# A change to a kernel

A Trainium2 kernel in raw Bass. Each change is traced through the code before it is run; then its result is given, and at the end why.

## The inputs

From the reference program:

~~~python
D_MODEL = 2048
BATCH = 1
SEQ = 512
DEPTH = 1
DEC_BATCH = 8
DEC_SEQ = 1
PAST_LEN = 2048
PAGE_SIZE = 128
N_HEADS = 16
N_KV_HEADS = 2
HEAD_DIM = 64
GROUP = N_HEADS // N_KV_HEADS
ATTN_WIDTH = N_HEADS * HEAD_DIM
KV_WIDTH = N_KV_HEADS * HEAD_DIM
WINDOW = 128
BLOCK = WINDOW
ROPE_THETA = 10000.0
CONV_WIDTH = D_MODEL // 2
CONV_K = 3
D_FF = 5632
PLE_DIM = 256
RMS_EPS = 1e-6
IN_COLS = ATTN_WIDTH + 2 * KV_WIDTH + 3 * CONV_WIDTH + 2 * D_MODEL
kernel_name = "hybrid_swa_sink_shortconv_convffn_step"
_drawn_inputs = setup_inputs
def setup_inputs(seed: int = 0) -> dict:
    key = jax.random.key(seed)
    ks = jax.random.split(key, 26)
    f32 = jnp.float32
    def nrm(k, shape, scale=1.0):
        return jax.random.normal(k, shape, f32) * scale
    def gain(k):
        return 1.0 + 0.05 * jax.random.normal(k, (DEPTH, D_MODEL), f32)
    return {
        "x_prompt": nrm(ks[0], (BATCH, SEQ, D_MODEL)),
        "x_sample": nrm(ks[1], (DEC_BATCH, DEC_SEQ, D_MODEL)),
        "state_attn_k": nrm(ks[2], (DEPTH, DEC_BATCH, WINDOW, N_KV_HEADS, HEAD_DIM)),
        "state_attn_v": nrm(ks[3], (DEPTH, DEC_BATCH, WINDOW, N_KV_HEADS, HEAD_DIM)),
        "state_conv": nrm(ks[4], (DEPTH, DEC_BATCH, CONV_K - 1, CONV_WIDTH)),
        "state_ffn_conv": nrm(ks[5], (DEPTH, DEC_BATCH, CONV_K - 1, D_FF)),
        "p_prompt": nrm(ks[6], (DEPTH, BATCH, SEQ, PLE_DIM)),
        "p_sample": nrm(ks[7], (DEPTH, DEC_BATCH, DEC_SEQ, PLE_DIM)),
        "norm_mix_pre": gain(ks[8]),
        "norm_mix_post": gain(ks[9]),
        "norm_ffn_pre": gain(ks[10]),
        "norm_ffn_post": gain(ks[11]),
        "w_in": nrm(ks[12], (DEPTH, D_MODEL, IN_COLS), D_MODEL ** -0.5),
        "attn_sinks": nrm(ks[13], (DEPTH, N_HEADS), 0.5),
        "conv_w": nrm(ks[14], (DEPTH, CONV_K, CONV_WIDTH), CONV_K ** -0.5),
        "w_attn_branch": nrm(ks[15], (DEPTH, ATTN_WIDTH, D_MODEL), ATTN_WIDTH ** -0.5),
        "w_conv_branch": nrm(ks[16], (DEPTH, CONV_WIDTH, D_MODEL), CONV_WIDTH ** -0.5),
        "b_gate": nrm(ks[17], (DEPTH, 2, D_MODEL), 0.02),
        "w_o": nrm(ks[18], (DEPTH, D_MODEL, D_MODEL), D_MODEL ** -0.5),
        "w_ffn_up": nrm(ks[19], (DEPTH, D_MODEL, 2 * D_FF), D_MODEL ** -0.5),
        "ffn_conv_w": nrm(ks[20], (DEPTH, CONV_K, D_FF), CONV_K ** -0.5),
        "ffn_conv_b": nrm(ks[21], (DEPTH, D_FF), 0.02),
        "w_ffn_down": nrm(ks[22], (DEPTH, D_FF, D_MODEL), D_FF ** -0.5),
        "w_ple": nrm(ks[23], (DEPTH, PLE_DIM, D_MODEL), PLE_DIM ** -0.5),
        "w_ple_gate": nrm(ks[24], (DEPTH, D_MODEL, D_MODEL), D_MODEL ** -0.5),
    }
def setup_inputs(seed=0):
    import zlib
    import numpy as np
    out = dict(_drawn_inputs(seed))
    spreads = {}
    factors = {'attn_sinks': 8.0, 'b_gate': 8.0, 'ffn_conv_b': 5.062}
    for name, (base, spread) in spreads.items():
        noise = np.random.default_rng([zlib.crc32(name.encode()), seed]).standard_normal(out[name].shape)
        drawn = base * np.exp(spread * noise) if base else spread * noise
        out[name] = __import__('jax').numpy.asarray(drawn.astype(out[name].dtype))
    for name, factor in factors.items():
        out[name] = (out[name] * factor).astype(out[name].dtype)
    return out
~~~

## The kernel

This version passes the check below. Parts that the changes do not touch are left out, as marked.

~~~python
from contextlib import ExitStack
import concourse.bass as bass
from concourse import mybir
import numpy as np
P = 128
D = 2048
KD = D // P
TP, TS = 512, 8
T = TP + TS
HALF = T // 2
HD, NH, NKV, GRP = 64, 16, 2, 8
KA = NH * HD // P
# ... lines 13 to 16 left out
BLK = 128
# ... lines 18 to 20 left out
KH = 8
U_Q, U_CONV, U_SIG = 2, 6, 18
U_O, N_O = 32, KD // 2
U_UP = U_O + KD // 2
U_DOWN = U_UP + KF
DOWN_NK = (8, 8, 6)
U_GATE = U_DOWN + 8 * 3
U_END = U_GATE + KD // 2
SETS = ((0, U_O, 8), (U_O, 8, 8), (U_UP, KF, 8),
        (U_DOWN, 8, 8), (U_DOWN + 8, 8, 8), (U_DOWN + 16, 8, 6), (U_GATE, 8, 8))
NBR = 2 * KD
PLAIN = (0, U_UP, U_GATE)
# ... lines 33 to 50 left out
def h_of(u, j, h=0):
    return 14 * u + 2 * j + h + (2 * NBR if u >= U_O else 0) + (NPH if u >= U_UP else 0)
# ... lines 53 to 62 left out
def build(nc, sstream, x_in, p_in, chan_in, sinkp_in, sinks_in, cstate_in, fstate_in,
# ... lines 64 to 67 left out
    with ExitStack() as ctx:
# ... lines 69 to 152 left out
        before = sub("before", [P, BLK])
# ... lines 154 to 174 left out
        pl_sb = [sub(f"pl_sb{i}", [P, 2, T]) for i in range(2)]
        xx_sb = [sub(f"xx_sb{i}", [P, 2, T]) for i in range(2)]
# ... lines 177 to 208 left out
        pair = [ctx.enter_context(nc.psum_tensor(f"pair{i}", [P, 2, 512], f32)) for i in range(4)]
# ... lines 210 to 236 left out
        S_GATE = len(SETS) - 1
# ... lines 238 to 289 left out
        def f_tile(t):
            c = min(t // 16, 2)
            upper, k = divmod(t - 16 * c, DOWN_NK[c])
# ... lines 293 to 309 left out
        def slot_free(eng, s, j):
            if s == 1 and j == 6:
                eng.wait_ge(v_used, BR_H + 2 * NBR)
            elif s:
                before = HOLDS[s - 1].index(HOLDS[s][j])
                eng.wait_ge(v_used, h_of(SETS[s][0] - 1, before, 1) + 1)
        def sem(name):
            return ctx.enter_context(nc.semaphore(name))
# ... lines 318 to 385 left out
        v_used = sem("v_used")
# ... lines 387 to 395 left out
        c11_out = sem("c11_out")
        c12_out = sem("c12_out")
        c21_out = sem("c21_out")
        c22_out = sem("c22_out")
# ... lines 400 to 404 left out
        h2_rdy = sem("h2_rdy")
# ... lines 406 to 421 left out
        pl_in = [sem(f"pl_in{i}") for i in range(2)]
        xx_in = [sem(f"xx_in{i}") for i in range(2)]
        sig_ready = sem("sig_ready")
        gated = sem("gated")
        x_out = sem("x_out")
# ... lines 427 to 431 left out
        def _(sp):
            def load(r, parts=(2, 0, 1, 3)):
                nk = DOWN_NK[2] if r_of(U_DOWN + 16) <= r < r_of(U_GATE) else KH
                for q in parts:
# ... lines 436 to 441 left out
                    elif r >= 2:
                        w, j = unit_of(r - 2), (5, 5, 4, 6)[q]
                        if w in PLAIN:
                            sp.wait_ge(v_used, h_of(w, 0) + (6, 14, 6, 14)[q])
                        elif in_fp32(w, j):
                            sp.wait_ge(v_used, h_of(w, j, 1) + 1)
# ... lines 448 to 451 left out
            def kv_piece(q, a, b, done):
                c = slice(a % KH * P, (a % KH + b - a) * P)
                sp.dma_start(s_raw[0][q][:, c], sstream[0, q, :, c]).then_inc(done, 16)
# ... lines 455 to 462 left out
            for dst, src in ((ident[:, :], ident_in),
# ... lines 464 to 466 left out
                sp.dma_start(dst, src).then_inc(tab_ready, 16)
            load(2)
            for dst, src in ((kold_out, kstate_in), (vold_out, vstate_in),
                             (cold_out, cst1_in), (fold_out, fst1_in)):
                sp.dma_start(dst, src).then_inc(copy_done, 16)
# ... lines 472 to 500 left out
            sp.wait_ge(v_used, h_of(u, 1, 1) + 1)
# ... lines 502 to 507 left out
            sp.wait_ge(v_used, h_of(u, 6, 1) + 1)
# ... lines 509 to 519 left out
            def product_done(u, j):
                sp.wait_ge(v_used, h_of(u, j, 1) + 1)
            PIECES = (("11", 0, 0), ("12", 0, 1), ("21", 1, 0), ("22", 1, 1))
            def x_piece(u, dram, n, slot):
                name, upper, half = PIECES[n]
# ... lines 525 to 533 left out
            def f_store(t):
                def forms(a):
                    return f_scr[a:a + 2, :, row, :].rearrange("n p t -> p n t")
                upper, k, row = f_tile(t)
# ... lines 538 to 610 left out
            def gate_in(i):
                if i == 0:
                    sp.wait_ge(v_used, h_of(U_GATE - 1, 6, 1) + 1)
                if i == 1:
                    sp.wait_ge(v_used, h_of(U_GATE + 1, 5, 1) + 1)
                    sp.wait_ge(o_rdy, 14 * S_GATE + 2 * low_order(S_GATE).index(5) + 2)
                    sp.wait_ge(t4_done, 2 * of_form(S_GATE) + 2)
# ... lines 618 to 621 left out
                sp.dma_start((pl_sb[i % 2] if i else pl_first)[:, :, :], ple_scr[:, 2 * i:2 * i + 2, :])\
                  .then_inc(pl_in[i % 2], 16)
                if i >= 3:
                    sp.wait_ge(x_out, 2 * i - 2)
                if i:
                    sp.dma_start(xx_sb[i % 2][:, :, :], x2_scr[:, 2 * i:2 * i + 2, :])\
                      .then_inc(xx_in[i % 2], 16)
            def gate_store(i):
                for n in range(2):
                    sp.wait_ge(x_out, 2 * i + n + 1)
# ... lines 632 to 656 left out
        def _(pe):
# ... lines 658 to 765 left out
            def bank_of(j, parity):
                a, b = banks[(parity, 3, parity, 2, parity, 3, parity)[j]]
                return pair[a][:, b, 0:HALF]
            def banks_free(s, u, j, parity):
                copies = 1 - earlier(u, s)
                if j == 0 and not (isinstance(u, int) and u < 2):
                    pe.wait_ge(c21_out, u - 1)
                if j == 1 and not (isinstance(u, int) and u == 0):
                    pe.wait_ge(c12_out, u)
                if j == 2:
                    pe.wait_ge(r1_out, u + copies)
                if j == 3 and not (isinstance(u, int) and u == 0):
                    pe.wait_ge(c11_out, u)
                if j == 4:
                    pe.wait_ge(r2_out, u + copies)
                if j == 5:
# ... lines 782 to 789 stand in the diff
                pe.wait_ge(sq_ready, KD + n + 1)
                for h in range(2):
                    mm = pe.matmul(pair[2][:, h, 0:HALF], ones[:, :],
                                   sq_x[n % 7][:, h * HALF:(h + 1) * HALF],
                                   start=n == 0, stop=False, skip_group_check=True)
                mm.then_inc(xsq_summed, 1)
            def rest_of_sum():
                pe.wait_ge(sq_added, KD - 1 + KD - 7)
                for h in range(2):
                    mm = pe.matmul(pair[2][:, h, 0:HALF], ones[:, :],
                                   sq_sum[:, h * HALF:(h + 1) * HALF],
                                   start=False, stop=True, skip_group_check=True)
                mm.then_inc(sum_ready, 1)
# ... lines 803 to 808 stand in the diff
                for k in range(nk * 2):
                    pe.wait_ge((h_rdy, None, u_rdy, None, None, None, xn_rdy)[s],
# ... lines 811 to 817 stand in the diff
                        for h in range(2):
                            src = (y_sb[:, k, h * HALF:(h + 1) * HALF] if s == S_GATE
                                   else x_half(k, h))
                            a, b = outs[h]
                            mm = pe.matmul(pair[a][:, b, 0:HALF],
                                           s_raw[r % 2][q][:, k % KH * P:(k % KH + 1) * P], src,
                                           start=k == 0, stop=k == nk * 2 - 1, skip_group_check=True)
                    if k >= 2:
                        mm.then_inc(v_used, 1)
                    if k in also:
                        also[k]()
            def raw_product(s, u, j, parity):
# ... lines 830 to 835 left out
                for h in range(2):
                    if j in (0, 3, 6):
                        pe.wait_ge(s_rdy[r % 2][{0: 0, 3: 1, 6: 3}[j]], need)
                    elif j == 1:
                        sum_ready_1(pe, u, h)
                    else:
                        pe.wait_ge({2: s2_done, 4: s3_done, 5: s4_done}[j],
# ... lines 843 to 848 stand in the diff
                    w = w_src(u, j, h)
                    for kk in range(kh):
                        k = h * kh + kk
                        if s == 1 and is_first(u) and j in (0, 3, 5):
# ... lines 853 to 856 left out
                    mm.then_inc(v_used, 1)
            def first_unit(s):
                if SETS[s][0] in PLAIN:
# ... lines 860 to 870 left out
            def split_product(s, u, j, parity, weights):
# ... lines 872 to 876 left out
                for h in range(2):
# ... lines 878 to 880 left out
                    for kk in range(kh):
                        k = h * kh + kk
                        for n, (wt, r) in enumerate(((v_hi, hi), (v_hi, lo), (v_lo, hi))):
# ... lines 884 to 887 left out
                    mm.then_inc(v_used, 1)
            def unit(s, u, parity, also={}):
                u0 = SETS[s][0]
                late = s_of(u0 + 2, 0) - 14 * (u0 + 2)
                if -1 in also:
                    also[-1]()
                for j in range(7):
                    split_product(s, u, j, parity,
                                  lambda h: (14 * u + (2 * j + h + late + 1),
                                             (14 * parity + 2 * j + h + late) % 4))
# ... lines 898 to 916 left out
            def ple_tile(t):
# ... lines 918 to 920 left out
                if t == 1:
                    pe.wait_ge(c11_out, U_UP)
                    pe.wait_ge(c12_out, U_UP)
# ... lines 924 to 937 left out
                mm.then_inc(v_used if t % 2 else ple_done, 1)
# ... lines 939 to 942 left out
            def branch_step(m, p, n):
# ... lines 944 to 951 left out
                for h in range(2):
# ... lines 953 to 965 left out
                    mm.then_inc(v_used, 1)
# ... lines 967 to 992 left out
        def _(act):
# ... lines 994 to 1022 left out
            def v_high(n):
                if n >= len(SPLIT):
                    return
                if n >= 4:
                    act.wait_ge(v_used, used_by(n - 4) + 1)
# ... lines 1028 to 1038 left out
            def o_high(s, j):
                u0 = SETS[s][0]
                if s == 1:
                    act.wait_ge(v_used, BR_H + (NBR if j < 4 else 2 * NBR))
                elif s == 2 and j == 0:
                    act.wait_ge(v_used, PLE_H + NPH)
                elif s:
                    act.wait_ge(v_used, h_of(u0 - 1, j, 1) + 1)
# ... lines 1047 to 1050 left out
                if s == S_GATE and j == 6:
                    act.wait_ge(y_stored[0], 32)
                for h in range(2):
                    if 3 <= s <= 5:
                        act.wait_ge(op_in[j], 16 * (s - 2 + (j < 4)))
                    elif j in (1, 2, 4, 6):
                        act.wait_ge({1: t1_done, 2: t2_done, 4: t3_done, 6: t4_done}[j],
                                    2 * of_form(s) + h + 1)
                    else:
                        act.wait_ge((h_rdy, merged_ready, h2_rdy, None, None, None, xn_rdy)[s],
                                    (KD if s == S_GATE else 0) + (4 * h + 4 if j == 0 else KH + 4 * h + 4))
                    nc.scalar.activation(o_hi[j][:, halves(s, h), :], raw_of(s, j)[:, halves(s, h), :],
                                         ACT.Copy).then_inc(o_hi_rdy, 1)
            def copied(u, j, dst, done):
                act.wait_ge(v_used, h_of(u, j, 1) + 1)
                a, b = ((0, u % 2), (1, 1), (0, u % 2))[j]
                nc.scalar.activation(dst, pair[a][:, b, 0:HALF], ACT.Copy).then_inc(done, 1)
# ... lines 1068 to 1081 left out
            def early_unit(s, evac):
# ... lines 1083 to 1092 left out
                for n in range(4):
                    v_high(nxt + n)
                evac(u, 9)
                o_high(s, 5)
                evac(u, 11)
# ... lines 1098 to 1108 stand in the diff
                    o_high(s, j)
            def second_unit(s, evac):
                u = SETS[s][0] + 1
                nxt = s_of(u + 1, 0)
                for i in range(14):
# ... lines 1114 to 1119 left out
                    elif u - 1 in PLAIN:
                        if i == 1:
                            o_high(s, 5)
                        if u < U_GATE and i == 3:
# ... lines 1124 to 1126 left out
            def unit(u, evac, ahead=14):
                n = s_of(u, 0)
                for i in range(14):
# ... lines 1130 to 1132 left out
                    if u == U_GATE + 2 and i == 2:
                        o_high(S_GATE, 6)
            def by(s, evac, first=None, last=14):
# ... lines 1136 to 1139 left out
                else:
                    if u0 not in PLAIN:
# ... lines 1142 to 1145 left out
            def y_square(u, m):
# ... lines 1147 to 1150 left out
                act.wait_ge((c11_out, c22_out, c12_out, c21_out)[m], u + 1)
# ... lines 1152 to 1231 left out
            def h_evac(u, i):
                d, k = d_h[u % 2], kind(u)
                late = 7 if u == 1 else 0
# ... lines 1235 to 1265 left out
            def br_high(n, k):
                act.wait_ge(br_in[k // 2], 16 * n + 16)
                if n:
                    act.wait_ge(v_used, h_of(U_O - 1, 6, 1) + 1)
                nc.scalar.activation(br_hi(n, k), br_raw[n][:, k, :], ACT.Copy)\
                  .then_inc(br_hi_rdy, 1)
            for k in range(KA):
                if k == 0:
                    act.wait_ge(v_used, h_of(U_O - 1, 3, 1) + 1)
# ... lines 1275 to 1290 left out
            def ple_evac(t):
                if t % 2 == 0:
                    act.wait_ge(ple_done, t // 2 + 1)
                else:
                    act.wait_ge(v_used, PLE_H + t // 2 + 1)
                if t < 4:
                    act.wait_ge(v_used, h_of(U_UP - 1, 6, 1) + 1)
                nc.scalar.activation(two(ple_sb[:, t, :]), both((3, 1, 0)[t % 3]), ACT.Copy)\
                  .then_inc(ple_free, 1)
            def square_x(n):
                act.wait_ge(xn_rdy, n + 1)
                if n == 0:
                    act.wait_ge(v_used, h_of(U_UP - 1, 6, 1) + 1)
# ... lines 1304 to 1319 left out
            for n in range(11):
                for t in tiles_before.get(n, ()):
# ... lines 1322 to 1341 left out
            def tap(t):
                u = U_UP + t
                act.wait_ge(c11_out, u + 1)
                act.wait_ge(c12_out, u + 1)
# ... lines 1346 to 1349 left out
            def up_evac(u, i):
                t = u - U_UP
                z = fzb[u % 2]
                late = 6 if t == 1 else 0
                if i == late and t:
                    tap(t - 1)
                if i == (0 if is_first(u) else 1):
                    if t >= 2:
                        act.wait_ge(fconv_ready, t - 1)
                    copied(u, 0, z[:, 2:2 + HALF], r1_out)
                if i == 3:
# ... lines 1361 to 1367 stand in the diff
            act.wait_ge(x_stored[2], 16)
            act.wait_ge(x_stored[3], 16)
            act.wait_ge(x_stored[0], 16)
            plain_unit(2, fzb[0][:, 2:2 + HALF], fzb[0][:, 2 + HALF:2 + T], g_half[0][:, :],
                       f_low[:, 0, 0, :])
# ... lines 1373 to 1384 left out
            y_square(U_GATE - 1, 3)
            half_root(1, 0)
            warm(ACT.Sigmoid, 5)
            def d_of(u):
                return d_first if u == U_GATE else d_sb[u % 2]
            def sigmoid(u, n):
                act.wait_ge(c11_out if n == 0 else c22_out, u + 1)
                act.wait_ge(c12_out if n == 0 else c21_out, u + 1)
                d = d_of(u)
                nc.scalar.activation(d[:, n, :], d[:, n, :], ACT.Sigmoid).then_inc(sig_ready, 1)
            def gate_evac(u, i):
                g = u - U_GATE
                d = d_of(u)
                late = 3 if g == 1 else 0
                if i == late and g:
                    sigmoid(u - 1, 0)
                if i == 1 + late and g:
                    sigmoid(u - 1, 1)
                if i == (0 if is_first(u) else 1):
                    if g == 1:
                        act.wait_ge(x2_stored[0], 16)
                        act.wait_ge(o_rdy, 14 * S_GATE + 2)
                        act.wait_ge(t3_done, 2 * of_form(S_GATE) + 2)
                    if g == 2:
                        act.wait_ge(x_out, 2)
# ... lines 1410 to 1413 left out
                    copied(u, 1, d[:, 1, HALF:T], r5_out)
                if i == 5:
                    copied(u, 2, d[:, 0, HALF:T], r2_out)
            act.wait_ge(v_used, h_of(U_GATE - 1, 6, 1) + 1)
# ... lines 1418 to 1425 stand in the diff
                k = 0
                def done(self, ins):
                    ins.then_inc(dve_step, 1)
                    self.k += 1
                def wait(self):
                    dve.wait_ge(dve_step, self.k)
            st = Steps()
            def invert(roots):
                dve.wait_ge(root_rdy, roots)
                st.done(dve.reciprocal(rstd[:, :], rstd[:, :]))
            def half_invert(roots, h):
                dve.wait_ge(root_rdy, roots)
                half = rstd[:, h * HALF:(h + 1) * HALF]
                st.done(dve.reciprocal(half, half))
            for k in range(1, KD):
                dve.wait_ge(sq_ready, k + 1)
                if k == 1:
                    ins = dve.tensor_tensor(sqacc1[:, :], sq_a[0][:, :], sq_a[1][:, :], ALU.add)
                else:
                    dve.wait_ge(sq_added, k - 1)
                    ins = dve.tensor_tensor(sqacc1[:, :], sqacc1[:, :], sq_a[k % 2][:, :], ALU.add)
                ins.then_inc(sq_added, 1)
            invert(1)
            def h_row(k):
                dve.wait_ge(kv_used, k + 1)
                dve.tensor_tensor(x_tile(k), x_tile(k), two(rstd[:, :]), ALU.mult).then_inc(h_rdy, 1)
            def states():
                dve.wait_ge(tab_ready, 16 * 7)
                for nb, wcol, state, dst in ((KA, C_CONVW, cst_sb, cs_s), (KF, C_FCONVW, fst_sb, fs_s)):
                    if nb == KF:
                        dve.wait_ge(state_done, 1)
                    for j, o_ in ((0, dst), (1, cst_tmp)):
                        st.done(dve.tensor_tensor(
                            o_[:, 0:nb, :], state[:, :, :, j],
                            chan[:, wcol + nb * j:wcol + nb * (j + 1)].unsqueeze(2)
                            .to_broadcast([P, nb, TS]), ALU.mult))
                    st.wait()
                    dve.tensor_tensor(dst[:, 0:nb, :], dst[:, 0:nb, :], cst_tmp[:, 0:nb, :],
                                      ALU.add).then_inc(state_done, 1)
            def kv_evac(n):
                dve.wait_ge(kv_used, KD)
                dve.tensor_tensor(two((k_in, vT_sb)[n][:, :]), both(2 + n), two(rstd[:, :]), ALU.mult)\
                   .then_inc(kv_out, 1)
            def sine(r):
# ... lines 1470 to 1472 left out
                dve.tensor_tensor(rope_s[r % 2][:, :], rope_s[r % 2][:, :], sin[:, :], ALU.mult)\
                   .then_inc(rope_sin, 1)
            def cosine(r):
                src = d_h[(U_Q + r // 2) % 2][:, r % 2, :] if r < KA else k_in[:, :]
                dve.wait_ge(rope_in[r % 2], 64 * (r // 2 + 1))
                dve.tensor_tensor(src, src, cos[:, :], ALU.mult).then_inc(rope_cos, 1)
            def turn_q(r):
                src = d_h[(U_Q + r // 2) % 2][:, r % 2, :] if r < KA else k_in[:, :]
                dst = src if r < KA else kT_sb[:, BLK:BLK + T]
                dve.wait_ge(rope_cos, r + 1)
                dve.wait_ge(rope_sin, r + 1)
                dve.tensor_tensor(dst, src, rope_s[r % 2][:, :], ALU.add).then_inc(rope_done, 1)
# ... lines 1485 to 1498 left out
            def sample_max():
# ... lines 1500 to 1505 left out
                st.wait()
                dve.wait_ge(sample_act, 2)
                st.done(dve.tensor_reduce(sm[:, 0, :], ss_sb[:, :, :], AX.X, ALU.max))
                st.wait()
                st.done(dve.tensor_scalar(sm[:, 0, :], sm[:, 0, :], sinks[0:SR, :], None, ALU.max))
                st.wait()
# ... lines 1512 to 1515 left out
            def sample_prob():
                dve.wait_ge(sample_act, 4)
                st.done(dve.tensor_reduce(sm[:, 3, :], ss_sb[:, :, :], AX.X, ALU.add))
                st.wait()
                st.done(dve.tensor_tensor(sm[:, 3, :], sm[:, 3, :], sm[:, 2, :], ALU.add))
                st.wait()
                st.done(dve.reciprocal(sm[:, 4, :], sm[:, 3, :]))
                st.wait()
# ... lines 1524 to 1542 left out
            def shifts(n):
# ... lines 1544 to 1548 left out
                st.wait()
                st.done(dve.scalar_tensor_tensor(out=small[:, 0, 0:4], in0=small[:, 0, 0:4], scalar=SCALE,
                                                 in1=sk, op0=ALU.mult, op1=ALU.max))
                st.wait()
                st.done(dve.tensor_scalar(small[:, 1, 0:4], small[:, 0, 0:4], -1.0, None, ALU.mult))
                st.wait()
                dve.tensor_tensor(small[:, 2, 0:4], sk, small[:, 0, 0:4], ALU.subtract)\
                   .then_inc(m_ready, 1)
            def probabilities(n):
# ... lines 1558 to 1560 left out
                st.wait()
                st.done(dve.reciprocal(small[:, 5, 0:4], small[:, 3, 0:4]))
                st.wait()
                dve.tensor_tensor(s_sb[:, :, :], s_sb[:, :, :],
                                  small[:, 5, 0:4].unsqueeze(2).to_broadcast([P, 4, BLK]),
                                  ALU.mult).then_inc(prob_ready, 1)
            def turned(n):
# ... lines 1568 to 1570 left out
                for j in range(2):
                    dve.tensor_tensor(pT_sb[:, j, :, :], bank[3].rearrange("p (h s) -> p h s", h=4),
                                      half_of[:, j, :].unsqueeze(1).to_broadcast([P, 4, BLK]),
                                      ALU.mult).then_inc(pT_out, 1)
            def z_of(m):
                return d_h[(U_CONV + 3 * m + 1) % 2]
            def conv_z(m, n):
# ... lines 1578 to 1581 left out
                dve.tensor_tensor(z, z, d_h[(u + 1) % 2][:, n, :], ALU.mult).then_inc(z_rdy, 1)
# ... lines 1583 to 1594 left out
            def conv_tap0(m, n):
                j = 2 * m + n
                z, c = z_of(m)[:, n, :], cv[n]
                st.wait()
                dve.scalar_tensor_tensor(out=c[:, 2:TP], in0=z[:, 0:TP - 2], scalar=conv_w(0, j),
                                         in1=c[:, 2:TP], op0=ALU.mult, op1=ALU.add).then_inc(cv_rdy, 1)
            def conv_b(m, n):
# ... lines 1602 to 1606 left out
                dve.tensor_tensor(d, d, cv[n][:, :], ALU.mult).then_inc(b_rdy, 1)
# ... lines 1608 to 1611 left out
            def v_low(n):
# ... lines 1613 to 1618 left out
                if SPLIT[n][0] == "br":
                    ins = dve.scalar_tensor_tensor(out=v_lo[:, n % 4, 0:width], in0=src, scalar=0.5,
                                                   in1=high, op0=ALU.mult, op1=ALU.subtract)
                else:
                    ins = dve.tensor_tensor(v_lo[:, n % 4, 0:width], src, high, ALU.subtract)
# ... lines 1624 to 1630 left out
            def s1(u, h):
# ... lines 1632 to 1634 left out
                if u:
                    last = h if nk_of(u) == nk_of(u - 1) else 1
                    if is_second(u - 1) or is_first(u - 1) and u - 1 not in PLAIN:
                        dve.wait_ge(v_used, h_of(u - 1, 1, last) + 1)
# ... lines 1639 to 1650 left out
            def s2(u, h):
                if u >= U_END:
                    return
                if in_fp32(u, 0):
                    dve.wait_ge(v_used, h_of(u, 0, h) + 1)
# ... lines 1656 to 1658 left out
            def s4(u, h):
                loaded(u, 1)
                if in_fp32(u, 3):
                    dve.wait_ge(v_used, h_of(u, 3, h) + 1)
# ... lines 1663 to 1665 left out
            def rows_done(u, k):
                dve.wait_ge(v_used, h_of(u, 0) + max(k - 1, 1))
# ... lines 1668 to 1693 left out
            def o_low(s, j):
                if s == S_GATE and j == 5:
                    slot_free(dve, s, 5)
                for h in range(2):
                    if s < S_GATE or j not in (0, 3, 5):
                        u = SETS[s][0]
                        dve.wait_ge(v_used, h_of(u + 1 if in_fp32(u + 1, j) else u, j, h) + 1)
                    dve.wait_ge(o_hi_rdy, 14 * s + 2 * j + h + 1)
                    k = halves(s, h)
                    dve.tensor_tensor(lo_of(s, j)[:, k, :], raw_of(s, j)[:, k, :],
                                      o_hi[j][:, k, :].bitcast(f32), ALU.subtract).then_inc(o_rdy, 1)
# ... lines 1705 to 1707 left out
            def produced(u, j):
                dve.wait_ge(v_used, h_of(u, j, 1) + 1)
# ... lines 1710 to 1731 left out
            def h2_row(k):
                rows_done(U_UP, k)
                dve.tensor_tensor(x_tile(k), x_tile(k), two(rstd[:, :]), ALU.mult).then_inc(h2_rdy, 1)
# ... lines 1735 to 1762 left out
            def plain_unit(s):
                u = SETS[s][0]
                if s == 2:
                    for k in range(KH):
                        h2_row(k)
                    dve.wait_ge(h2_rdy, KH)
# ... lines 1769 to 1771 left out
                if s == 2:
                    for k in range(KH, KD):
                        h2_row(k)
                        if k == KH + 5:
                            dve.wait_ge(h2_rdy, KH + 4)
# ... lines 1777 to 1779 left out
                    dve.wait_ge(h2_rdy, KD)
# ... lines 1781 to 1787 left out
                if s == S_GATE:
                    o_low(s, 0)
            def second_unit(s, evac):
                u = SETS[s][0] + 1
                nxt = s_of(u + 1, 0)
                lows = {1: 3, 3: 1, 4: 5, 5: 2, 9: 4} if s == S_GATE else {2 * j + 1: j for j in range(6)}
                if s == 2:
                    lows = {1: 0, 3: 1, 5: 2, 13: 3}
                for i in range(14):
# ... lines 1797 to 1810 left out
                    if i in lows and i < 13:
                        o_low(s, lows[i])
# ... lines 1813 to 1816 left out
                    if i in lows and i == 13:
                        o_low(s, lows[i])
                evac(u, 13)
            def unit(u, evac, last):
# ... lines 1821 to 1826 left out
                for i in range(14):
                    if i in first:
                        evac(u, i)
                    if (u, i // 2, i % 2) in place and s_of(u, i // 2, i % 2) + 4 < n + ahead:
                        v_low(s_of(u, i // 2, i % 2) + 4)
                    if is_second(u) and i == 1:
# ... lines 1833 to 1840 stand in the diff
                        s4(u, i - 4)
                    if i in (8, 9) and u != U_O - 1 and u + 1 not in PLAIN:
                        s1(u + 1, i - 8)
                    if i in (10, 11) and u != U_O - 1 and u + 1 not in PLAIN:
                        s3(u + 1, i - 10)
# ... lines 1846 to 1849 left out
            def by(s, evac, first=None):
# ... lines 1851 to 1854 left out
                else:
                    if u0 in PLAIN:
# ... lines 1857 to 1862 left out
            def sums(u, i, d11, d12, d22):
                if i == 7:
                    produced(u, 3)
                    dve.wait_ge(r1_out, u + 1 - earlier(u))
                    dve.tensor_tensor(d11, y_bank, d11, ALU.add).then_inc(c11_out, 1)
                if i == 9:
                    produced(u, 4)
                    dve.wait_ge(r5_out, u + 1 - earlier(u))
                    dve.tensor_tensor(d22, x_bank(u), d22, ALU.add).then_inc(c22_out, 1)
                if i == 11:
                    produced(u, 5)
                    dve.wait_ge(r2_out, u + 1 - earlier(u))
                    dve.tensor_tensor(d12, z_bank, d12, ALU.add).then_inc(c12_out, 1)
            def add_square(u, m):
# ... lines 1877 to 1880 left out
                dve.tensor_tensor(sq_acc[:, half, :], sq_acc[:, half, :], sq_h[:, n % 2, :], ALU.add)\
                   .then_inc(sq_h_added, 1)
            def y_evac(adds, squares=False):
                def evac(u, i):
                    n = (u - U_O) if u < U_UP else (u - U_DOWN) % 8
                    ta, tb = y_sb[:, 2 * n, :], y_sb[:, 2 * n + 1, :]
                    d11, d12, d21, d22 = ta[:, 0:HALF], ta[:, HALF:T], tb[:, 0:HALF], tb[:, HALF:T]
                    if adds and i == 1:
                        produced(u, 0)
                        dve.tensor_tensor(d11, x_bank(u), d11, ALU.add).then_inc(r1_out, 1)
                    if adds and i == (2 if is_first(u) else 3):
                        produced(u, 1)
                        dve.tensor_tensor(d22, z_bank, d22, ALU.add).then_inc(r5_out, 1)
                    if adds and i == 5:
                        produced(u, 2)
                        dve.tensor_tensor(d12, x_bank(u), d12, ALU.add).then_inc(r2_out, 1)
# ... lines 1897 to 1908 left out
                    if i == 13:
                        produced(u, 6)
                        if adds:
                            dve.tensor_tensor(d21, x_bank(u), d21, ALU.add).then_inc(c21_out, 1)
# ... lines 1913 to 1994 left out
            st.wait()
# ... lines 1996 to 1999 left out
            def branch(m):
                dve.wait_ge(v_used, BR_H + 2 * m + 2)
# ... lines 2002 to 2004 left out
                if m < KD:
                    if m == 0:
                        dve.wait_ge(v_used, h_of(U_O - 1, 6, 1) + 1)
                    dve.scalar_tensor_tensor(out=row, in0=g, scalar=1.0, in1=both(2 + m % 2),
                                             op0=ALU.add, op1=ALU.mult).then_inc(br_free, 1)
                else:
                    if m > KD:
                        dve.wait_ge(merged_ready, t)
                    dve.scalar_tensor_tensor(out=two(ma_sb[:, :]), in0=g, scalar=1.0, in1=both(2 + m % 2),
                                             op0=ALU.add, op1=ALU.mult).then_inc(br_free, 1)
                    dve.wait_ge(br_free, m + 1)
                    dve.tensor_tensor(row, row, two(ma_sb[:, :]), ALU.add).then_inc(merged_ready, 1)
# ... lines 2017 to 2041 left out
            def new_x(gain, turn, after={}):
                def product(k):
                    dve.scalar_tensor_tensor(out=y_sb[:, k, :], in0=y_sb[:, k, :],
                                             scalar=chan[:, gain + k:gain + k + 1], in1=rstd[:, :],
                                             op0=ALU.mult, op1=ALU.mult).then_inc(xu_rdy, 1)
                def add(k):
# ... lines 2048 to 2064 left out
            st.wait()
            new_x(C_MIXPOST, 0, {2: lambda: v_low(PLE_S + 4), 4: lambda: v_low(PLE_S + 5),
                                 6: lambda: v_low(PLE_S + 6), 8: lambda: v_low(PLE_S + 7)})
            def late_row(n):
                dve.wait_ge(xn_rdy, n + 1)
                dve.tensor_scalar(x_tile(n), two(y_sb[:, n, :]), chan[:, C_FFNPRE + n:C_FFNPRE + n + 1],
                                  None, ALU.mult).then_inc(u_late, 1)
            def square_add(i):
# ... lines 2073 to 2081 left out
                dve.tensor_tensor(to, a, b, ALU.add).then_inc(sq_added, 1)
# ... lines 2083 to 2087 left out
            st.wait()
            def conv(t, step):
# ... lines 2090 to 2093 left out
                if step == 0:
                    if t == 0:
                        dve.wait_ge(u_late, 3)
                    dve.wait_ge(c11_out, U_UP + t + 1)
                    dve.wait_ge(c12_out, U_UP + t + 1)
# ... lines 2099 to 2104 left out
                if step == 1:
                    dve.wait_ge(conv_tap, t + 1)
                    dve.scalar_tensor_tensor(out=fcv[:, 0:TP], in0=z[:, 1:TP + 1], scalar=w(1),
                                             in1=fcv[:, 0:TP], op0=ALU.mult, op1=ALU.add)\
                       .then_inc(conv_step, 1)
                if step == 2:
                    dve.wait_ge(conv_step, 2 * t + 2)
                    dve.scalar_tensor_tensor(out=fcv[:, 0:TP], in0=z[:, 2:TP + 2], scalar=w(2),
                                             in1=fcv[:, 0:TP], op0=ALU.mult, op1=ALU.add)\
                       .then_inc(fconv_ready, 1)
            def f_out(t):
# ... lines 2116 to 2121 left out
                if t == 0:
                    st.done(dve.tensor_tensor(ge[:, :], ge[:, :], rstd[:, :], ALU.mult))
                    st.wait()
                upper, k, _ = f_tile(t)
# ... lines 2126 to 2128 left out
                elif uppers(t):
                    dve.wait_ge(up_stored, 48 * uppers(t))
                dst = fo if upper else f_low[:, k, :, :]
                if t:
                    dve.tensor_tensor(dst[:, 0, :], ge[:, 0:HALF], x_bank(u), ALU.mult)\
                       .then_inc(c21_out, 1)
                else:
                    dve.tensor_tensor(dst[:, 0, :], ge[:, 0:HALF], dst[:, 0, :], ALU.mult)\
                       .then_inc(f_first, 1)
                dve.wait_ge(c22_out, u + 1)
                dve.tensor_tensor(dst[:, 1, :], ge[:, HALF:T], g_half[t % 2][:, :], ALU.mult)\
                   .then_inc(f_ready, 1)
            def form(t, j):
                upper, k, _ = f_tile(t)
                if not upper:
# ... lines 2144 to 2156 left out
                       .then_inc(forms_rdy, 1)
                if j == 4:
                    dve.wait_ge(low_stored, 16 * lowers(t))
                    dve.tensor_tensor(b11, f_diff[:, 0, :], b11, ALU.subtract).then_inc(forms_rdy, 1)
# ... lines 2161 to 2167 stand in the diff
                    dve.wait_ge(c12_out, U_UP + 1)
                    dve.tensor_tensor(first, first, rstd[:, :], ALU.mult).then_inc(u_late, 1)
                if t == 1:
# ... lines 2171 to 2177 stand in the diff
                if t != 1:
                    sums(u, i, z[:, 2:2 + HALF], z[:, 2 + HALF:2 + T], g_half[u % 2][:, :])
            dve.wait_ge(pool_set, 7)
            by(2, up_evac)
# ... lines 2182 to 2195 left out
            st.wait()
            new_x(C_FFNPOST, 1)
            dve.wait_ge(xn_rdy, 2 * KD)
            def d_of(u):
                return d_first if u == U_GATE else d_sb[u % 2]
            def gate_mul(u, n):
                i = u - U_GATE
                d, pl = d_of(u), pl_sb[u % 2] if i else pl_first
                dve.wait_ge(sig_ready, 2 * i + n + 1)
                dve.wait_ge(pl_in[i % 2], 16 * (i // 2 + 1))
                dve.tensor_tensor(d[:, n, :], d[:, n, :], pl[:, n, :], ALU.mult).then_inc(gated, 1)
            def gate_add(u, n):
                i = u - U_GATE
                d = d_of(u)
                if i:
                    dve.wait_ge(xx_in[i % 2], 16 * ((i + 1) // 2))
                xx = xx_sb[u % 2][:, n, :] if i else y_sb[:, n, :]
                dve.wait_ge(gated, 2 * i + n + 1)
                dve.tensor_tensor(d[:, n, :], d[:, n, :], xx, ALU.add).then_inc(x_out, 1)
            def gate_evac(u, i):
                d = d_of(u)
                if u > U_GATE:
                    muls, adds = ((6, 7), (10, 11)) if u == U_GATE + 1 else ((1, 2), (3, 6))
                    if i in muls:
                        gate_mul(u - 1, muls.index(i))
# ... lines 2221 to 2233 stand in the diff
            pool.memset(eps, EPS).then_inc(pool_set, 1)
            pool.memset(kT_sb[:, 0:BLK], 0.0).then_inc(pool_set, 1)
            pool.memset(v_tok[:, 0, :], 0.0).then_inc(pool_set, 1)
            pool.wait_ge(h_rdy, KD)
# ... lines 2238 to 2240 left out
            def half_turn(r):
                u = U_Q + r // 2
                if r < KA:
                    for n in ((c11_out, c12_out), (c22_out, c21_out))[r % 2]:
# ... lines 2245 to 2285 left out
            def add_first_sum(u):
# ... lines 2287 to 2290 left out
                if in_fp32(w, 1):
                    pool.wait_ge(v_used, h_of(w, 1, 1) + 1)
# ... lines 2293 to 2299 left out
                pool.dma_start(s_one[:, 0:n], sstream[r_of(u), 3, :, 0:n], accum_op=ALU.add).then_inc(s1_dma, 16)
# ... lines 2301 to 2314 left out
def kernel(**inputs):
# ... lines 2316 to 2337 left out
    lower, upper = range(KH), range(KH, 2 * KH)
# ... lines 2339 to 2389 left out
    outs = dict(y=(KD, P, T), kT=(P, BLK + TS), vT=(P, BLK + TS), ctail=(P, KA, TS + 2),
# ... lines 2391 to 2418 left out
~~~

## The check

Each version is built for the chip and then run in the instruction-level simulator with its race detector on. The run must end, and the outputs must be finite and agree with the reference within bounds. A version can fail by a data race, a semaphore race, a deadlock, NaN or inf, wrong values, a read of memory that it has not written, or a refusal by the build. The simulator fills memory that was never written with NaN and refuses most reads of bytes that still belong to an earlier tile.

## Change 1, to the kernel above

~~~diff
--- before.py
+++ after.py
@@ -782,8 +782,10 @@
                     pe.wait_ge(r5_out, u + copies)
                 if j == 6:
                     pe.wait_ge(c22_out, u + 1)
-                if isinstance(u, int) and u - 1 in PLAIN and j in (0, 3):
-                    pe.wait_ge(c11_out if j == 0 else c22_out, u)
+                if isinstance(u, int) and u - 1 in PLAIN and j == 3:
+                    pe.wait_ge(c22_out, u)
+                if isinstance(u, int) and u == 1 and j == 0:
+                    pe.wait_ge(c11_out, u)
             def x_sum(n):
                 if n == 0:
                     pe.wait_ge(root_rdy, 3)
@@ -803,6 +805,7 @@
             def plain_unit(s, also={}):
                 u, _, nk = SETS[s]
                 r = r_of(u)
+                upper = ((3, 0) if u else (0, 1), (1, 1))
                 if u:
                     for e in (c11_out, c12_out, c22_out, c21_out):
                         pe.wait_ge(e, u)
@@ -811,7 +814,7 @@
                                (KD if s == S_GATE else 0) + (min(k + 1, KD - 2) if s == 2 else k + 1))
                     if s == 2 and k >= KD - 2:
                         pe.wait_ge(u_late, k - KD + 3)
-                    for n, outs in enumerate((((0, 1), (1, 1)), ((0, 0), (1, 0)))):
+                    for n, outs in enumerate((upper, ((0, 0), (1, 0)))):
                         q = 2 * n + k // KH
                         if k % KH == 0:
                             pe.wait_ge(s_rdy[r % 2][q], 16 * (r // 2 + 1))
@@ -843,6 +846,8 @@
                                    2 * (u - earlier(u)) + h + 1)
                     if 3 <= s <= 5:
                         pe.wait_ge(op_in[j], 16 * (s - 2 + (j < 4)))
+                    elif s == 2 and j in (0, 3, 5):
+                        pe.wait_ge(h2_rdy, KD if j else KH)
                     elif j in (1, 2, 4, 6):
                         pe.wait_ge({1: t1_done, 2: t2_done, 4: t3_done, 6: t4_done}[j],
                                    2 * of_form(s) + h + 1)
@@ -1098,11 +1103,11 @@
                 o_high(s, 6)
             def plain_unit(s, d11, d12, d22, d21):
                 u = SETS[s][0]
-                early = 1 if s == 2 else 5
+                early = {0: 5, 2: 1, S_GATE: 3}[s]
                 for j in range(early):
                     o_high(s, j)
                 act.wait_ge(v_used, h_of(u, 6, 1) + 1)
-                for dst, (a, b), done in ((d11, (0, 1), c11_out), (d12, (1, 1), c12_out),
+                for dst, (a, b), done in ((d11, (3, 0) if u else (0, 1), c11_out), (d12, (1, 1), c12_out),
                                           (d22, (1, 0), c22_out), (d21, (0, 0), c21_out)):
                     nc.scalar.activation(dst, pair[a][:, b, 0:HALF], ACT.Copy).then_inc(done, 1)
                 for j in range(early, 2 if s == 2 else 5):
@@ -1361,7 +1366,7 @@
                     if t >= 2:
                         act.wait_ge(f_ready, t - 1)
                     copied(u, 1, g_half[u % 2][:, :], r5_out)
-                if i == 4 + late and t:
+                if i == (12 if t == 2 else 4 + late) and t:
                     gelu(t - 1)
                 if i == 5:
                     copied(u, 2, z[:, 2 + HALF:2 + T], r2_out)
@@ -1418,8 +1423,16 @@
             d = d_first
             plain_unit(S_GATE, d[:, 0, 0:HALF], d[:, 0, HALF:T], d[:, 1, HALF:T], d[:, 1, 0:HALF])
             by(S_GATE, gate_evac)
-            sigmoid(U_END - 1, 0)
-            sigmoid(U_END - 1, 1)
+            def last_sigmoids():
+                u = U_END - 1
+                d = d_of(u)
+                act.wait_ge(c22_out, u + 1)
+                nc.scalar.activation(d[:, 1, HALF:T], d[:, 1, HALF:T], ACT.Sigmoid).then_inc(sig_ready, 1)
+                sigmoid(u, 0)
+                act.wait_ge(v_used, h_of(u, 6, 1) + 1)
+                nc.scalar.activation(d[:, 1, 0:HALF], pair[0][:, u % 2, 0:HALF], ACT.Sigmoid)\
+                  .then_inc(sig_ready, 1)
+            last_sigmoids()
         @block.vector
         def _(dve):
             class Steps:
@@ -1833,8 +1846,8 @@
                         o_low(set_of(u), 4)
                     if is_second(u) and i == 13:
                         o_low(set_of(u), 5)
-                    if u == U_UP + 2 and i in (1, 3, 5):
-                        o_low(2, 4 + i // 2)
+                    if u == U_UP + 2 and i in (2, 6, 8):
+                        o_low(2, {2: 4, 6: 5, 8: 6}[i])
                     elif is_second(u - 1) and u != U_UP + 2 and i == (5 if u > U_GATE else 1):
                         o_low(set_of(u), 6)
                     if i in (4, 5):
@@ -2161,7 +2174,7 @@
             def up_evac(u, i):
                 t = u - U_UP
                 z = fzb[u % 2]
-                late = 7 if t == 1 else 0
+                late = {1: 7, 2: 9}.get(t, 0)
                 if t == 1 and i == 5:
                     first = fzb[0][:, 2:2 + T]
                     dve.wait_ge(c11_out, U_UP + 1)
@@ -2171,7 +2184,7 @@
                     sums(u, i, z[:, 2:2 + HALF], z[:, 2 + HALF:2 + T], g_half[u % 2][:, :])
                 if t and late <= i <= late + 2:
                     conv(t - 1, i - late)
-                if t and i == (11 if t == 1 else 6):
+                if t and i == {1: 11, 2: 13}.get(t, 6):
                     f_out(t - 1)
                 if t and i in (5, 7, 8, 9):
                     form(t - 1, {5: 1, 7: 2, 8: 6, 9: 4}[i])
@@ -2221,13 +2234,30 @@
                     if i in adds:
                         gate_add(u - 1, adds.index(i))
                 sums(u, i, d[:, 0, 0:HALF], d[:, 0, HALF:T], d[:, 1, HALF:T])
-                if i == 13:
+                if i == 13 and u < U_END - 1:
                     produced(u, 6)
                     dve.tensor_copy(d[:, 1, 0:HALF], x_bank(u)).then_inc(c21_out, 1)
             by(S_GATE, gate_evac)
-            for n in range(2):
-                gate_mul(U_END - 1, n)
-                gate_add(U_END - 1, n)
+            def last_half(a, b, sigmoids):
+                u = U_END - 1
+                d, pl, xx = d_of(u)[:, 1, a:b], pl_sb[u % 2][:, 1, a:b], xx_sb[u % 2][:, 1, a:b]
+                dve.wait_ge(sig_ready, sigmoids)
+                st.done(dve.tensor_tensor(d, d, pl, ALU.mult))
+                st.wait()
+                return dve.tensor_tensor(d, d, xx, ALU.add)
+            def last_rows():
+                u = U_END - 1
+                i = u - U_GATE
+                dve.wait_ge(pl_in[i % 2], 16 * (i // 2 + 1))
+                dve.wait_ge(xx_in[i % 2], 16 * ((i + 1) // 2))
+                st.done(last_half(HALF, T, 2 * i + 1))
+                d = d_of(u)[:, 0, :]
+                dve.wait_ge(sig_ready, 2 * i + 2)
+                st.done(dve.tensor_tensor(d, d, pl_sb[u % 2][:, 0, :], ALU.mult))
+                st.wait()
+                dve.tensor_tensor(d, d, xx_sb[u % 2][:, 0, :], ALU.add).then_inc(x_out, 1)
+                last_half(0, HALF, 2 * i + 3).then_inc(x_out, 1)
+            last_rows()
         @block.gpsimd
         def _(pool):
             pool.memset(ones[:, :], 1.0).then_inc(pool_set, 1)
~~~

### Trace

1. The diff, in order.
- `banks_free`: the wait on `c11_out` for j=0 stays only for u=1; `c22_out` stays for j=3.
- PE `plain_unit`: the first output moves from PSUM (0,1) to (3,0) when u>0.
- `raw_product`: s=2 with j in (0,3,5) now waits on `h2_rdy`.
- ACT `plain_unit`: `early` becomes 3 for the gate set; the d11 copy reads (3,0).
- ACT `up_evac`: `gelu(1)` moves from i=4 to i=12 of t=2.
- ACT tail: `last_sigmoids` makes three pieces, the third read straight from PSUM.
- DVE `unit`: `o_low(2,4..6)` moves to i=2,6,8.
- DVE `up_evac`: `conv(1)` goes to i=9..11 and `f_out(1)` to i=13.
- DVE tail: the last `c21_out` copy is gone; `last_rows` replaces the multiplies and adds.

2. Unit numbers: U_O=32, KF=44, U_UP=40, U_DOWN=84, U_GATE=108, U_END=116. The plain units are 0, 40 and 108. `copied` gives product 0 the bank (0, u%2), so units 41 and 109 start in (0,1).

3. Is (0,1) free for product 0 of unit 41 without the c11 wait? Unit 40 now writes (3,0), (1,1), (0,0) and (1,0), never (0,1). Its predecessor 39 used (0,1), and plain's `pe.wait_ge(e, u)` over all four c semaphores at 40 covers that. Unit 109 follows in the same way from 107, with waits at 108. Unit 1 keeps its wait, because u=0 still uses (0,1). Products 1 and 3 keep `c12_out` and `c11_out`/`c22_out`. Nothing collides.

4. Did the removed wait also order the operand? Before, c11 of unit 40 came after ACT's `o_high(2,0)`, which waits for `h2_rdy` 8. Product 0 of unit 41 reads x rows that `h2_row` rewrites in place. The new line `pe.wait_ge(h2_rdy, KD if j else KH)` gives 8 for j=0 and 16 for j=3,5. By `o_high`, j=0 takes rows 0..7 and the others rows 8..15; `h2_rdy` rises once per row in order. For the gate set, plain already waited for every `xn_rdy` row. That replaces the ordering. No new cycle appears: row 15's own wait is only on v_used of unit 40, and the old c11 needed `h2_rdy` 8 too.

5. Who else uses (3,0)? Branch steps use `both(2 + m % 2)`, long before unit 40. `ple_evac` reads pair `(3,1,0)[t % 3]`, so with the 16 tiles t=15 reads pair 3. Plain unit 40 has no `ple_free` wait of its own. The old banks already needed tiles 13 (pair 1) and 14 (pair 0) evacuated, so some ordering exists in the omitted PE and ACT lines. Whether it reaches tile 15 is not printed. `x_sum` writes pair 2. At the gate set, any sum in pair 3 must be read by ACT before rstd, and xn_rdy follows rstd. So the printed lines show no collision, but tile 15 stays an unseen point.

6. ACT copy side: PE and ACT both use `(3, 0) if u else (0, 1)`. The copy waits for `h_of(u,6,1)+1`. For the gate set o_high 0..2 run first, then the copies, then 3 and 4. The o_hi_rdy order by j is unchanged. The plain matmuls need no o_hi, so no cycle.

7. Unit 42 (t=2). DVE: conv(1) at 9,10,11; f_out(1) at 13. ACT: gelu(1) at 12 needs fconv_ready 2 from DVE i=11; f_out(1) at 13 needs the gelu. ACT i=3 needs `f_ready` 1, given at t=1, i=11. At t=3 ACT i=1 needs fconv_ready 2 and i=3 needs f_ready 2, both issued in unit 42. PE unit 43, j=0, waits for c21_out 42, which f_out(1) gives; f_out(1) does not depend on unit 43. Order holds.

8. Does `tap(1)` at ACT i=0 wait for conv step 0, now at i=9? That would stop r1_out, needed by DVE i=7. The printed part of tap waits on c11_out and c12_out for itself. Step 1 waits on conv_tap and step 2 on both conv_step increments, which fits a tap independent of step 0. The rest of tap is omitted, so no cycle is shown.

9. Data lifetimes there. f_out(1) reads x_bank(41)=(0,1) while PE unit 42 uses (0,0), so there is no bank overlap on that access. g_half[1] is rewritten at t=3 only after f_ready 2. fcv is rewritten at t=3, after f_out(1) has followed gelu(1). fzb[1] is held by fconv_ready 2. form(1,·) at i=5..9 precedes f_out(1), but f_tile(1) gives upper=0 and form applies only to upper tiles. Closed.

10. o_low(2,4) at i=2, (2,5) at 6 and (2,6) at 8, against PE products at i=8, 10 and 12. DVE i=7 waits product 3 and i=9 waits product 4; each low part is issued before the wait that would need its product. The order of o_rdy counts is still 4,5,6.

11. Tail counts. i=7; sig_ready is 14 after unit 114. The three sigmoids make 15, 16, 17, in order row 1 upper half, row 0, row 1 lower half. DVE waits for 15, 16, 17 in that order. pl_in[1] waits for 64 and xx_in[1] for 64, as the old formulas give. The third sigmoid waits for the final v_used and reads (0, 115%2)=(0,1), the bank DVE copied before. ScalarE may read PSUM, as the Trainium skill's PSUM page states.

12. Is row 1 whole at x_out 16? Its upper add increments dve_step through `st.done`. The next `st.wait()` and the one inside the last half cover that. Row 0's add gives x_out 15, the last add 16, matching `2 * i + n + 1`. Each mul→add pair has st.wait between, which the VectorE page requires for a same-engine read after write. The missing last c21_out and gated increments have no printed waiter: sigmoid(u,1) and gate_add are not called for unit 115.

13. Weighing: no printed line yields a fault. The riskiest new access is plain unit 40 writing (3,0) after PLE tile 15, whose closing line is among the omitted ones; next is tap against the later conv. The riskiest access that printed lines do close is product 0 of unit 41 reading rows, closed by the h2_rdy wait. The forecast is a pass, with a data race as the main alternative.

Verdict before the run: it passes the check (chance of passing: 75 in 100).

### Result

The version passed the check. It also gave the right result on a Trainium2 chip.

## Why change 1 passed

A near version failed with a data race:

~~~text
RaceCondition: Single-core race (core 0)
READ(raw4_60) without proper synchronization with prior op WRITE(raw4_60) which is DVE instruction #1558, but this READ is only synchronized with DVE instructions through #1556.
Prior Instruction I-23424 : DVE TensorTensor wait:S[v_used]>=633 out=[dt.float32@raw4_60_set:[[8320, 128], [2080, 2], [1, 260]]] in=[dt.float32@raw4_60_set:[[8320, 128], [2080, 2], [1, 260]], dt.float32@rstd_160_set:[[520, 128], [1, 520]]] op=AluOpType.mult  update:S[h2_rdy]++1
[cut]
~~~

From that version to this one:

~~~diff
--- before.py
+++ after.py
@@ -847,4 +847,6 @@
                     if 3 <= s <= 5:
                         pe.wait_ge(op_in[j], 16 * (s - 2 + (j < 4)))
+                    elif s == 2 and j in (0, 3, 5):
+                        pe.wait_ge(h2_rdy, KD if j else KH)
                     elif j in (1, 2, 4, 6):
                         pe.wait_ge({1: t1_done, 2: t2_done, 4: t3_done, 6: t4_done}[j],
~~~

The place most easily broken is product 0 of unit U_UP + 1. The change drops its wait on `c11_out`. ACT issued that copy after `o_high(2, 0)`, which waits for `h2_rdy` 8, so the PSUM wait also guarded the rows that `h2_row` scales in place. Moving `plain_unit`'s first output to (3,0) frees bank (0,1), but says nothing about those rows. The added `pe.wait_ge(h2_rdy, KD if j else KH)` does: 8 for product 0, 16 for products 3 and 5.

The near version differs only by that branch. Its message names a DVE multiply by `rstd_160_set` that increments `h2_rdy` and waits for `v_used` 633. `h_of(U_UP, 0)` is 632 if NPH is 8, and `max(k - 1, 1)` is 1 for k of 0 to 2, so the write is likely row 0, 1 or 2. The reader is cut; it is likely the PE's raw product 0, synchronized with DVE only through #1556 while the write is #1558. The message gives the rule: a read needs synchronization with the earlier write. Before the change, the `c11_out` wait protected product 0. The right result on a Trainium2 chip was also obtained.

The trace in hindsight. The forecast was right. Step 4 decided it: it found that the removed `c11_out` wait also ordered the scaled rows, and that the new `h2_rdy` wait replaces it with 8 and 16. The near version's race confirms that this was the real risk.



Steps 5, 7 and 8 rested partly on left-out lines: PLE tile 15 in pair 3 against the write to (3,0), the waits inside `gelu`, and the rest of `tap` against the later `conv(1)`. Step 5's account of sums before the gate set is also a guess. The pass settles these doubts for this version: no race or deadlock was reported there.

To carry over. When a move to another PSUM bank makes an evacuation wait look needless, check what else that wait ordered through its producer's own earlier waits, above all operands rewritten in place, and see that something still orders the read after their writer, as the direct wait on `h2_rdy` does here.
